# A change to a kernel

A Trainium2 kernel in raw Bass. Each change is traced through the code before it is run; then its result is given, and at the end why.

## The inputs

From the reference program:

~~~python
D_MODEL = 1024
BATCH = 1
SEQ = 512
DEPTH = 2
GRID_W = 64
Q_BLOCK = 128
ROPE_THETA = 10000.0
EPS = 1e-6
N_HEADS_A = 8
N_KV_A = 2
GROUP_A = N_HEADS_A // N_KV_A
HEAD_DIM_A = 64
WIDTH_A = N_HEADS_A * HEAD_DIM_A
N_HEADS_B = 8
Q_LORA = 384
KV_LORA = 256
QK_NOPE = 64
QK_ROPE = 32
V_DIM_B = 64
WIDTH_B = N_HEADS_B * V_DIM_B
IN_SIZES = (WIDTH_A, N_KV_A * HEAD_DIM_A, N_KV_A * HEAD_DIM_A, Q_LORA, KV_LORA, QK_ROPE, D_MODEL, D_MODEL)
IN_COLS = sum(IN_SIZES)
N_MOD = 6
N_EXPERTS = 16
N_GROUPS = 4
EXPERTS_PER_GROUP = N_EXPERTS // N_GROUPS
TOP_K = 2
D_EXPERT = 512
MOE_BLOCK = 128
kernel_name = "hybrid_gqa_mla_grouped_moe_encoder"
_drawn_inputs = setup_inputs
def setup_inputs(seed: int = 0) -> dict:
    key = jax.random.key(seed)
    ks = jax.random.split(key, 22)
    f32 = jnp.float32
    nrm = lambda k, shape, s: jax.random.normal(k, shape, f32) * s
    gain = lambda k, shape: 1.0 + 0.01 * jax.random.normal(k, shape, f32)
    return {
        "x": nrm(ks[0], (BATCH, SEQ, D_MODEL), 1.0),
        "c": nrm(ks[1], (BATCH, D_MODEL), 1.0),
        "w_ada": nrm(ks[2], (DEPTH, D_MODEL, N_MOD * D_MODEL), 0.5 * D_MODEL ** -0.5),
        "b_ada": nrm(ks[3], (DEPTH, N_MOD * D_MODEL), 0.01),
        "norm1": gain(ks[4], (DEPTH, D_MODEL)),
        "w_in": nrm(ks[5], (DEPTH, D_MODEL, IN_COLS), D_MODEL ** -0.5),
        "q_norm_a": gain(ks[6], (DEPTH, HEAD_DIM_A)),
        "k_norm_a": gain(ks[7], (DEPTH, HEAD_DIM_A)),
        "q_a_norm": gain(ks[8], (DEPTH, Q_LORA)),
        "kv_norm": gain(ks[9], (DEPTH, KV_LORA)),
        "w_q_b": nrm(ks[10], (DEPTH, Q_LORA, N_HEADS_B * (QK_NOPE + QK_ROPE)), Q_LORA ** -0.5),
        "w_kv_b": nrm(ks[11], (DEPTH, KV_LORA, N_HEADS_B * (QK_NOPE + V_DIM_B)), KV_LORA ** -0.5),
        "w_proj_a": nrm(ks[12], (DEPTH, WIDTH_A, D_MODEL), WIDTH_A ** -0.5),
        "w_proj_b": nrm(ks[13], (DEPTH, WIDTH_B, D_MODEL), WIDTH_B ** -0.5),
        "w_o": nrm(ks[14], (DEPTH, D_MODEL, D_MODEL), D_MODEL ** -0.5),
        "norm2": gain(ks[15], (DEPTH, D_MODEL)),
        "w_router": nrm(ks[16], (D_MODEL, N_EXPERTS), D_MODEL ** -0.5),
        "router_bias": nrm(ks[17], (N_EXPERTS,), 0.01),
        "w1": nrm(ks[18], (DEPTH, N_EXPERTS, D_MODEL, D_EXPERT), D_MODEL ** -0.5),
        "w3": nrm(ks[19], (DEPTH, N_EXPERTS, D_MODEL, D_EXPERT), D_MODEL ** -0.5),
        "w2": nrm(ks[20], (DEPTH, N_EXPERTS, D_EXPERT, D_MODEL), D_EXPERT ** -0.5),
        "norm_f": gain(ks[21], (D_MODEL,)),
    }
def setup_inputs(seed=0):
    import zlib
    import numpy as np
    out = dict(_drawn_inputs(seed))
    spreads = {}
    factors = {'norm1': 5.885,
     'q_norm_a': 8.0,
     'k_norm_a': 8.0,
     'q_a_norm': 8.0,
     'kv_norm': 8.0,
     'norm_f': 5.486}
    for name, (base, spread) in spreads.items():
        noise = np.random.default_rng([zlib.crc32(name.encode()), seed]).standard_normal(out[name].shape)
        drawn = base * np.exp(spread * noise) if base else spread * noise
        out[name] = __import__('jax').numpy.asarray(drawn.astype(out[name].dtype))
    for name, factor in factors.items():
        out[name] = (out[name] * factor).astype(out[name].dtype)
    return out
~~~

## The kernel

This version passes the check below. Parts that the changes do not touch are left out, as marked.

~~~python
from contextlib import ExitStack
import numpy as np
import concourse.bass as bass
from concourse import mybir
P = 128
D = 1024
SEQ = 512
NT = SEQ // P
NC = D // P
DEPTH = 2
NMOD = 6
GRID_W = 64
THETA = 10000.0
EPS = 1e-6
# ... lines 15 to 26 left out
R = 6
# ... lines 28 to 32 left out
ADA_PRE = 4
NX = 2 * D // P
ADA_IN = 8
TR = 69
# ... lines 37 to 51 left out
RANKED = E - STATIC
def rows_by_rank():
    first, rows = [None] * RANKED, [0] * RANKED
# ... lines 55 to 69 left out
TR_N1, TR_QK, TR_LAT, TR_KR, TR_N2, TR_X0 = 0, 8, 13, 18, 28, 36
TR_MLA = (20, 24)
AW = 2048
# ... lines 73 to 87 left out
def constants():
# ... lines 89 to 97 left out
    for width, cc, cs in ((HD, C_CA, C_SA), (RD, C_CB, C_SB)):
# ... lines 99 to 101 left out
        for at, f in ((cc, np.cos), (cs, np.sin)):
# ... lines 103 to 114 left out
    first, rows = rows_by_rank()
    for p, tiles in enumerate(TILES):
        for j, at, n in tiles:
            if EXPERT_RANK[j] is None:
                c[:, C_ST + STATIC + j] += n
                c[:, C_ST + j] = P * p + min(a for i, a, _ in tiles if i == j)
    c[:, C_BC:C_BC + RANKED] = first
    c[:, C_BC + RANKED:C_BC + 2 * RANKED] = rows
    return c
def trunk(nc, x_in, c_in, w_ada, b_ada, norm1, w_in, q_norm_a, k_norm_a, q_a_norm, kv_norm, w_q_b,
# ... lines 125 to 130 left out
    mod_d = nc.dram_tensor("mod_d", [DEPTH, NMOD * D], f32, kind="Internal").ap()
    xn_d = nc.dram_tensor("xn_d", [SEQ, D], f32, kind="Internal").ap()
    ys_d = nc.dram_tensor("ys_d", [SEQ * 2, D], f32, kind="Internal").ap()
    nx_v = w_ada.rearrange("l (p c) (q n) -> l q p c n", c=NC, n=P)
    mod_v = mod_d.rearrange("l (g q n) -> l g q n", q=4, n=512)
    ada_v = w_ada.rearrange("l (p c) (g n) -> l g p c n", c=NC, n=AW)
# ... lines 137 to 145 left out
    with ExitStack() as ctx:
        def sb(name, shape, dt=f32):
            return ctx.enter_context(nc.sbuf_tensor(name, shape, dt))
        def sem(name):
            return ctx.enter_context(nc.semaphore(name))
        ring = sb("ring", [P, R, 4096])
        x = sb("x", [P, NT, D])
        hT = sb("hT", [P, NC, SEQ])
        reg_a = sb("reg_a", [P, 4096])
        reg_b = sb("reg_b", [P, 5760])
        reg_c = sb("reg_c", [P, 3072])
        reg_d = sb("reg_d", [P, 2560])
        vb = sb("vb", [P, NT, 4 * HD])
        reg_f = sb("reg_f", [P, 2048])
        cst = sb("cst", [P, C_N])
        ones = sb("ones", [P, P])
        gain_qk = sb("gain_qk", [P, 2, HD])
        gain_l = sb("gain_l", [P, 5])
        gain_n = sb("gain_n", [P, 2 * DEPTH, NC])
        mod_c = sb("mod_c", [P, 2, NC])
        bias_c = sb("bias_c", [P, 2, NC])
        wr = sb("wr", [P, NC, E])
# ... lines 168 to 173 stand in the diff
        nmax = sb("nmax", [P, 4])
        lsum = sb("lsum", [P, 4])
        linv = sb("linv", [P, 4])
        cur = sb("cur", [P, 4, NC])
        gain1, gain2 = sb("gain1", [P, NC]), sb("gain2", [P, NC])
        flag_i = sb("flag_i", [1, 1], i32)
        order_i = sb("order_i", [1, RANKED], i32)
        lim = sb("lim", [P, 2, E])
        cond = sb("cond", [P, 2, NC])
        gw = sb("gw", [P, 2, NT])
        table = sb("table", [P, 2 * E], i32)
        cnt_i = sb("cnt_i", [P, E], i32)
        idx = sb("idx", [P, 1], i32)
        idy = sb("idy", [P, 1], i32)
# ... lines 188 to 207 left out
        mod_q = reg_b[:, 5120:5632]
# ... lines 209 to 212 left out
        g1_row, g2_row, nf_row = (reg_c[:, k * D:(k + 1) * D] for k in range(3))
# ... lines 214 to 229 left out
        nx_acc = reg_d[:, 0:2048]
        wo_t = reg_f[:, 0:1024].rearrange("p (b n) -> p b n", b=2)
        sq_j = reg_f[:, 1024:2048]
# ... lines 233 to 257 left out
        def scale2(c):
            return cur[:, 3, c:c + 1]
        def shift2(c):
            return cur[:, 2, c:c + 1]
        def slot(s, a, n):
            if s == R:
                return hT[:, :, :].rearrange("p c n -> p (c n)")[:, 0:a * n].rearrange("p (a n) -> p a n", a=a)
            if s == R + 1:
                return reg_a[:, 0:a * n].rearrange("p (a n) -> p a n", a=a)
            return ring[:, s, 0:a * n].rearrange("p (a n) -> p a n", a=a)
# ... lines 268 to 272 left out
        bank = [ctx.enter_context(nc.psum_tensor(f"bank{k}", [P, 512], f32)) for k in range(8)]
        def branch_bank(j, q):
            return bank[((2, 3), (7, 1))[j % 2][q]]
# ... lines 276 to 287 stand in the diff
        aa_s = sem("ada_piece_multiplied")
        mr_s = sem("mod_rows_ready")
# ... lines 290 to 292 left out
        nu_s = sem("next_piece_summed_over_chunks")
        nm_r = sem("next_mod_psum_ready")
# ... lines 295 to 298 left out
        cur_s = sem("layer_mod_ready")
        w_rdy = [sem(f"slot{k}_loaded") for k in range(R + 2)]
# ... lines 301 to 306 stand in the diff
        xn_s = sem("normed")
        tr_r = sem("transposes_ready")
        tr_e = sem("transposes_read")
# ... lines 310 to 333 left out
        p1_e = sem("gate_product_1_copied")
# ... lines 335 to 337 left out
        m_s = sem("merged")
# ... lines 339 to 377 left out
        def wait(eng, s, value):
            eng.wait_ge(s, value)
            eng.sem_inc(ticks, 1)
        def after(l):
            return nc.s_assert_within(l + 1, 1, DEPTH - 1, skip_runtime_bounds_check_because="inside If(l < DEPTH - 1)")
        def extra_blocks(eng, blocks, tables, body, new_table=None):
            most = eng.value_load(flag_i[0:1, 0:1], min_val=0, max_val=SEQ)
            with eng.If(most > 0):
                with eng.Fori(0, eng.snap((most + (P - 1)) >> 7)) as b:
                    if new_table is not None:
                        new_table(eng.snap(blocks), eng.snap(tables))
                    eng.reg_add(tables, tables, 1)
                    with eng.Fori(0, E) as e:
                        n = eng.value_load(cnt_i[0:1, bass.ds(e, 1)], min_val=0, max_val=SEQ)
                        with eng.If(n > b * P):
                            body(e, eng.snap(blocks))
                            eng.reg_add(blocks, blocks, 1)
# ... lines 395 to 405 stand in the diff
            def load(k, dst_shape, src):
                a, n = dst_shape
                sp.dma_start(slot(k % R, a, n), src).then_inc(w_rdy[k % R], 16)
            def load_z(layer, i):
                at, n = Z_ITEMS[i]
                load(i, (NC, n), in_v[layer, :, :, at:at + n])
# ... lines 412 to 417 stand in the diff
                    c = 2 * (i % 4)
                    load(ADA_ITEM[i], (2, AW), ada_v[l, 1 + i // 4][:, c:c + 2, :])
                def load_pa(k, at):
                    for s in range(2):
                        sp.dma_start(slot(k % R, 4, 512)[s * HD:(s + 1) * HD, :, :], pa_v[l, s][:, :, at:at + 512]).then_inc(w_rdy[k % R], 16)
                def load_heads(k, hf):
                    sp.dma_start(heads_q(k), qb_v[l, :, :, hf * 384:(hf + 1) * 384]).then_inc(w_rdy[k % R], 16)
                    for m in range(2):
                        for c in range(2):
                            sp.dma_start(heads_kv(k)[:, m, c].rearrange("p (h n) -> p h n", h=4),
                                         kvb_v[l, :, c, hf * 512:(hf + 1) * 512].rearrange("p (h m n) -> p m h n", h=4, m=2)[:, m]).then_inc(w_rdy[k % R], 16)
# ... lines 429 to 450 left out
                load(15, (NC, 512), in_v[l, :, :, ZC + D:ZC + D + 512])
                wait(sp, aa_s, l * ADA_IN + 6)
                load_pa(16, 0)
                sp.dma_start(both_proj[:, 1], pb_v[l, :, :, 0:512]).then_inc(w_rdy[16 % R], 16)
                wait(sp, aa_s, l * ADA_IN + 7)
                load(18, (NC, 512), in_v[l, :, :, ZC + 512:ZC + D])
                wait(sp, aa_s, l * ADA_IN + 8)
                load(19, (NC, 512), in_v[l, :, :, ZC + D + 512:ZC + 2 * D])
                wait(sp, p23_r, l * 8 + 4)
                load_pa(20, 512)
                load(21, (4, 512), pb_v[l, :, :, 512:D])
# ... lines 462 to 464 left out
                load(23, (NC, 512), wo_v[l, :, :, 512:D])
                def load_w1(j, e):
                    s = MOE_SLOT[j, 0]
                    sp.dma_start(slot(s, NC, F), w1_v[l * E + e]).then_inc(w_rdy[s], 16)
                def load_w3(j, e):
                    s = MOE_SLOT[j, 1]
                    sp.dma_start(slot(s, NC, F), w3_v[l * E + e]).then_inc(w_rdy[s], 16)
                def load_w2(j, e):
                    s = MOE_SLOT[j, 2]
                    sp.dma_start(slot(s, 4, D), w2_v[l * E + e]).then_inc(w_rdy[s], 16)
# ... lines 475 to 588 left out
                with sp.If(l < DEPTH - 1):
# ... lines 590 to 596 left out
                def body(e, n):
                    wait(sp, ov_free, n + 1)
                    sp.dma_start(slot(3, NC, F), w1_v[l * E + e]).then_inc(ov_w, 16)
                    sp.dma_start(slot(4, NC, F), w3_v[l * E + e]).then_inc(ov_w, 16)
                    sp.dma_start(slot(5, 4, D), w2_v[l * E + e]).then_inc(ov_w, 16)
# ... lines 602 to 613 left out
        def _(pool):
            pool.dma_start(cst[:, :], consts).then_inc(c_in_s, 16)
            pool.memset(ones[:, :], 1.0).then_inc(ones_s, 1)
            pool.dma_start(wr[:, :, :], w_router.rearrange("(p c) e -> p c e", c=NC)).then_inc(c_in_s, 16)
            pool.dma_start(rbias[:, :], router_bias.partition_broadcast(P)).then_inc(c_in_s, 16)
            for w, g in ((0, norm1), (1, norm2)):
# ... lines 620 to 625 stand in the diff
            with pool.Fori(0, DEPTH) as l:
                wait(pool, x2, l * NT + NT)
                pool.dma_start(gain_qk[:, 0, :], q_norm_a[l].partition_broadcast(P)).then_inc(gl_s, 16)
# ... lines 629 to 631 left out
                with pool.If(l < DEPTH - 1):
                    pool.dma_start(bias_c[:, :, :], b_ada[after(l), 0:2 * D].rearrange("(m p c) -> p m c", m=2, c=NC)).then_inc(nb_s, 16)
                for g in range(2):
                    if g == 0:
                        wait(pool, tr_r, l * TR + (TR_LAT + 5))
                    pool.dma_start(mod_q[0:P:32, :], b_ada_v[l, 1 + g]).then_inc(mb_s, 16)
                    wait(pool, mr_s, l * 2 + (g + 1))
                    pool.dma_start(mod_v[l, 1 + g], mod_q[0:P:32, :]).then_inc(mod_st, 16)
                    wait(pool, mod_st, l * 32 + (g * 16 + 16))
                pool.dma_start(cur[:, 2:4, :], mod_d[l, 3 * D:5 * D].rearrange("(m p c) -> p m c", m=2, c=NC)).then_inc(cur2_ld, 16)
                b11, b12 = hT[:, 0:4, 0:256], hT[:, 0:4, 256:512]
                b21, b22 = hT[:, 4:8, 0:256], hT[:, 4:8, 256:512]
# ... lines 644 to 651 left out
                pool.dma_start(g1_row, mod_d[l, 2 * D:3 * D].partition_broadcast(P)).then_inc(row_ld, 16)
                pool.dma_start(g2_row, mod_d[l, 5 * D:6 * D].partition_broadcast(P)).then_inc(row_ld, 16)
# ... lines 654 to 658 left out
                def gather(p):
                    b = p % 2
                    if p >= 2:
                        wait(pool, tr_r, l * TR + (TR_X0 + 2 if p == 2 else TR_X0 + 3 * (p - 2) + 1))
# ... lines 663 to 670 left out
                wait(pool, x1, l * 8 + 8)
# ... lines 672 to 678 left out
                def body(e, n):
# ... lines 680 to 689 left out
                    pool.sem_inc(ov_free, 1)
# ... lines 691 to 696 left out
                pool.sem_inc(ov_all, 1)
        @block.scalar
        def _(act):
            A = act.activation
            act.wait_ge(cond_in, 16)
            A(cond[:, 1, :], cond[:, 0, :], ACT.Sigmoid).then_inc(cond_e, 1)
            act.wait_ge(clr_s, 1)
            act.dma_start(mod_q[0:P:32, :], b_ada_v[0, 0]).then_inc(b_in, 16)
# ... lines 705 to 707 left out
            def square(base, t):
                if t >= 1:
                    act.wait_ge(sq_s, base * NT + t)
                A(sq_j, x[:, t, :], ACT.Square, accum_out=ssq[:, t:t + 1]).then_inc(sq_s, 1)
# ... lines 712 to 719 stand in the diff
                        ins = A(hT[:, cc, t * P:(t + 1) * P], bank[(g0 + k) % 2][:, c * P:(c + 1) * P], ACT.Identity,
                                scale=scale(cc), bias=shift(cc))
                    ins.then_inc(tr_e, 1)
            def evac(l, g, dst, **kw):
                act.wait_ge(tr_r, l * TR + (g + 1))
                A(dst, bank[g % 2][0:dst.shape[0], 0:SEQ], ACT.Identity, **kw).then_inc(tr_e, 1)
            def warm_root(n):
# ... lines 727 to 730 left out
                A(warm[:, :], ones[:, 0:1], ACT.Sqrt).then_inc(wm_s, 1)
            warm_root(0)
            with act.Fori(0, DEPTH) as l:
                warm_root(l + 1)
                for t in range(NT):
                    act.wait_ge(x2, l * NT + (t + 1))
                    square(l * 2, t)
# ... lines 738 to 740 left out
                    modulated(l, TR_N1, t, scale1, shift1)
                for i, (at, n) in enumerate(Z_ITEMS):
                    if i == 2:
                        for t in range(NT):
# ... lines 745 to 747 left out
                            A(zsq[:, t % 2, :], z[:, t, 0:640], ACT.Square).then_inc(zsq_s, 1)
                        act.wait_ge(zms_s, l * 2 + 1)
                        A(stz[:, :, 0:10], stz[:, :, 0:10], ACT.Sqrt).then_inc(zrt_s, 1)
                    for t in range(NT):
# ... lines 752 to 754 left out
                        if i == 1:
                            A(va[:, t, :], src[:, P:2 * P], ACT.Copy)
                            A(z[:, t, at:at + P], src[:, 0:P], ACT.Copy).then_inc(z_e, 1)
                        elif i == 0:
                            A(z[:, t, 0:512].rearrange("p (j s d) -> p s j d", s=2, j=4),
                              src[:, :].rearrange("p (s j d) -> p s j d", s=2, j=4), ACT.Copy).then_inc(z_e, 1)
                        else:
                            A(z[:, t, at:at + n], src[:, 0:n], ACT.Copy).then_inc(z_e, 1)
                        if i == 3:
# ... lines 764 to 768 left out
                            A(reg_f[:, 0:QL], z[:, t, Z_QL:Z_QL + QL], ACT.Square, accum_out=stz[:, t, 10:11])
                            A(reg_f[:, QL:QL + KVL], z[:, t, Z_KVL:Z_KVL + KVL], ACT.Square, accum_out=stz[:, t, 11:12]).then_inc(zl_s, 1)
                act.wait_ge(zms_s, l * 2 + 2)
                A(stz[:, :, 10:12], stz[:, :, 10:12], ACT.Sqrt).then_inc(zrt_s, 1)
# ... lines 773 to 776 left out
                for c in range(5):
                    evac(l, TR_LAT + c, (qlT[:, c, :] if c < 3 else kvlT[:, c - 3, :]), scale=gain_l[:, c:c + 1])
                def attend(u0, n, probT):
                    for k in range(n + 1):
                        if k < n:
                            u = u0 + k
                            for h in range(2):
# ... lines 784 to 787 left out
                                A(prob[:, u % 2, h, :], bank[4 + at][:, :], ACT.Exp, bias=nmax[:, at:at + 1],
                                  accum_out=lsum[:, at:at + 1]).then_inc(ex_s, 1)
                        if k >= 1:
                            u = u0 + k - 1
                            for h in range(2):
# ... lines 793 to 795 left out
                                A(probT[u % 2][:, h, :, :], bank[2 + h][:, :], ACT.Copy).then_inc(pt_e, 1)
                attend(0, 16, probT_a)
                for hf in range(2):
                    for g in range(2 * NT):
                        if hf == 0 and g == NT:
                            for k in range(2):
                                act.wait_ge(tr_r, l * TR + (TR_KR + 2))
                                A(kbT[HD:KD, 2 * k:2 * k + 2, :], bank[0][0:RD, :].unsqueeze(1).broadcast_to([RD, 2, SEQ]), ACT.Copy).then_inc(tr_e, 1)
                        act.wait_ge(nat_r, l * 16 + (hf * 8 + g + 1))
                        src = bank[4 + g % 2]
                        if g < NT:
                            A(qn[:, g, :, :], src[:, 0:384], ACT.Copy, scale=float(KD) ** -0.5).then_inc(nat_e, 1)
                        elif g < NT + 2:
                            h = 2 * (g - NT)
                            A(kbT[0:HD, h, :], src[0:HD, :], ACT.Copy)
                            A(kbT[0:HD, h + 1, :], src[HD:P, :], ACT.Copy).then_inc(nat_e, 1)
                        else:
                            t = 2 * (g - NT - 2)
                            A(vb[:, t:t + 2, :], src[:, :].rearrange("p (t n) -> p t n", t=2), ACT.Copy).then_inc(nat_e, 1)
# ... lines 815 to 817 left out
                def next_piece(q):
                    with act.If(l < DEPTH - 1):
                        if q:
                            wait(act, nu_s, l * NX + q)
                        act.dma_start(nx_w, nx_v[after(l), q]).then_inc(nl_s, 16)
                wait(act, o_e, l * UNITS + UNITS)
                for j in range(NC):
# ... lines 825 to 828 left out
                    A(sg_m[:, j % 2, 0, 0:256], bank[4][:, 0:256], ACT.Copy).then_inc(p1_e, 1)
                    act.wait_ge(gb_s, l * NC + (j + 1))
                    A(sg_m[:, j % 2, 1, :], sg_m[:, j % 2, 1, :], ACT.Sigmoid)
                    act.wait_ge(ga_s, l * NC + (j + 1))
                    A(sg_m[:, j % 2, 0, :], sg_m[:, j % 2, 0, :], ACT.Sigmoid).then_inc(sig_s, 1)
# ... lines 834 to 843 stand in the diff
                    for k in range(2):
                        act.wait_ge(tr_r, g + (k + 1))
                        for c in range(4):
                            cc = 4 * k + c
                            ins = A(xsT[:, b, cc, :], bank[(p0 + k) % 2][:, c * P:(c + 1) * P], ACT.Identity,
                                    scale=scale2(cc), bias=shift2(cc))
                        ins.then_inc(tr_e, 1)
                def expert(e, p, g, last=False):
                    act.wait_ge(h1_r, l * PASSES + e + 1)
                    A(sg_e, bank[4][:, :], ACT.Sigmoid).then_inc(sge_s, 1)
# ... lines 854 to 856 left out
                    act.wait_ge(tr_r, gu + 1)
                    A(uT[:, :, :], bank[p][:, :], ACT.Copy).then_inc(tr_e, 1)
                tokens_out(l * TR + TR_X0, 0, 0)
                for e in range(PASSES):
                    expert(e, e % 2, l * TR + (TR_X0 + 2 + 3 * e), last=e == PASSES - 1)
                def body(e, n):
                    for k in range(2):
                        act.wait_ge(ov_t, n * 3 + (k + 1))
                        for c in range(4):
                            cc = 4 * k + c
                            ins = A(xsT[:, 0, cc, :], bank[k][:, c * P:(c + 1) * P], ACT.Identity,
                                    scale=scale2(cc), bias=shift2(cc))
                        ins.then_inc(ov_te, 1)
                    act.wait_ge(ov_h, n * 2 + 1)
                    A(sg_e, bank[4][:, :], ACT.Sigmoid).then_inc(ov_g, 1)
                    act.wait_ge(ov_t, n * 3 + 3)
                    A(uT[:, :, :], bank[0][:, :], ACT.Copy).then_inc(ov_te, 1)
                wait(act, fl_s, l + 1)
                extra_blocks(act, n_ov, n_tab, body)
            warm_root(DEPTH + 1)
            for t in range(NT):
                act.wait_ge(x2, DEPTH * NT + t + 1)
                square(2 * DEPTH, t)
                root(2 * DEPTH, t)
        @block.vector
        def _(v):
            TT, TS, STT = v.tensor_tensor, v.tensor_scalar, v.scalar_tensor_tensor
            n_ov, n_tab = v.alloc_register("extra_blocks_dve"), v.alloc_register("extra_tables_dve")
            v.reg_mov(n_ov, 0)
# ... lines 886 to 901 stand in the diff
            def scaled(base, t):
                v.wait_ge(rt_s, base * NT + (t + 1))
                v.reciprocal(rstd[:, t:t + 1], ssq[:, t:t + 1])
                v.drain()
                return TS(xn[:, t, :], x[:, t, :], rstd[:, t:t + 1], None, ALU.mult).then_inc(xn_s, 1)
            def combine_first(layer, t):
                v.wait_ge(cg_s[t], layer * 16 + 16)
                STT(x[:, t, :], cy[t][:, 0, :], gw[:, 0, t:t + 1], x[:, t, :], ALU.mult, ALU.add)
            def combine_second(t):
                v.drain()
                STT(x[:, t, :], cy[t][:, 1, :], gw[:, 1, t:t + 1], x[:, t, :], ALU.mult, ALU.add).then_inc(x2, 1)
            def combine(layer, t):
                combine_first(layer, t)
# ... lines 915 to 924 left out
            with v.Fori(0, DEPTH) as l:
                v.tensor_copy(gain2[:, :], gain_n[:, bass.ds(l + DEPTH, 1), :].rearrange("p o c -> p (o c)"))
                v.tensor_copy(gain1[:, :], gain_n[:, bass.ds(l, 1), :].rearrange("p o c -> p (o c)"))
# ... lines 928 to 940 stand in the diff
                        v.tensor_copy(cur[:, 0:2, :], mod_c[:, :, :])
                        v.drain()
# ... lines 943 to 948 stand in the diff
                    v.tensor_reduce(stz[:, t, 0:10], zsq[:, t % 2, :].rearrange("p (h n) -> p h n", n=HD), X, ALU.add).then_inc(zst_s, 1)
                v.drain()
                TS(stz[:, :, 0:10], stz[:, :, 0:10], 1.0 / HD, EPS, ALU.mult, ALU.add).then_inc(zms_s, 1)
                v.wait_ge(gl_s, l * 64 + 64)
                TS(gain_qk[:, 0, :], gain_qk[:, 0, :], float(HD) ** -0.5, None, ALU.mult)
# ... lines 954 to 968 left out
                TS(stz[:, :, 10:11], stz[:, :, 10:11], 1.0 / QL, EPS, ALU.mult, ALU.add)
                TS(stz[:, :, 11:12], stz[:, :, 11:12], 1.0 / KVL, EPS, ALU.mult, ALU.add).then_inc(zms_s, 1)
# ... lines 971 to 973 left out
                for t in range(NT):
                    TS(z[:, t, Z_QL:Z_QL + QL], z[:, t, Z_QL:Z_QL + QL], stz[:, t, 10:11], None, ALU.mult)
                    ins = TS(z[:, t, Z_KVL:Z_KVL + KVL], z[:, t, Z_KVL:Z_KVL + KVL], stz[:, t, 11:12], None, ALU.mult)
# ... lines 977 to 983 left out
                def mod_rows(g):
                    v.wait_ge(aa_s, l * ADA_IN + (4 * g + 4))
                    v.wait_ge(mb_s, l * 32 + (16 * g + 16))
                    TT(mod_q, bank[0][:, :], mod_q, ALU.add).then_inc(mr_s, 1)
                def weight_sum(j, i):
                    item = 14 + 4 * (j // 4)
                    if j % 4 == 0 and i == 0:
                        for k in (item, item + 1):
                            v.wait_ge(w_rdy[k % R], l * (16 * slot_total(k % R)) + 16 * (PRE[k % R] + slot_loads(k)))
                    f = slice((j % 4) * P, (j % 4 + 1) * P)
                    wa, wb = slot(item % R, NC, 512)[:, :, f], slot((item + 1) % R, NC, 512)[:, :, f]
# ... lines 995 to 1006 left out
                def attend(u0, n, pairs):
                    for k in range(n + 3):
                        if 1 <= k < n + 1:
                            u = u0 + k - 1
                            for h in range(2):
# ... lines 1012 to 1015 left out
                                TS(prob[:, u % 2, h, :], prob[:, u % 2, h, :], linv[:, at:at + 1], None, ALU.mult).then_inc(pn_s, 1)
# ... lines 1017 to 1041 left out
                def next_sum(q):
                    with v.If(l < DEPTH - 1):
                        dst = nx_acc[:, q * P:(q + 1) * P]
                        v.wait_ge(nl_s, l * (16 * NX) + 16 * (q + 1))
                        TS(dst, nx_w[:, 0, :], cond[:, 0, 0:1], None, ALU.mult)
                        for c in range(1, NC):
                            v.drain()
# ... lines 1049 to 1055 stand in the diff
                    TT(part[:, 0], bank[0][:, 0:256], ga[:, 0:256], ALU.add)
                    v.drain()
                    TT(part[:, 1], bank[0][:, 256:512], part[:, 0], ALU.add)
# ... lines 1059 to 1062 left out
                       part[:, 1:2].broadcast_to([P, 2, 256]), ALU.add).then_inc(gb_s, 1)
                    v.wait_ge(p23_r, l * NC + (j + 1))
                    TT(ga, bank[5][:, :], ga, ALU.add).then_inc(ga_s, 1)
# ... lines 1066 to 1071 stand in the diff
                    v.wait_ge(yb_r, l * NC + (j + 1))
                    TT(gb, branch_bank(j, 1)[:, :], gb, ALU.mult)
                    v.drain()
                    TT(mT[:, j, :], mT[:, j, :], sg_m[:, j % 2, 1, :], ALU.add).then_inc(m_s, 1)
                    next_sum(2 * j + 1)
                v.wait_ge(row_ld, l * 48 + 48)
                for k in range(8):
                    t, n = k // 2, k % 2
                    v.wait_ge(wo_r, l * 8 + (k + 1))
                    TT(wo_t[:, k % 2, :], wo_bank(k)[:, :], g1_row[:, n * 512:(n + 1) * 512], ALU.mult)
                    v.drain()
# ... lines 1083 to 1090 stand in the diff
                    TT(dst[:, :, 0:2, 1], b[:, :, 0:2], b[:, :, 2:4], ALU.is_ge)
                    TT(dst[:, :, 2:4, 1], b[:, :, 2:4], b[:, :, 0:2], ALU.is_gt)
                    TT(dst[:, :, 0:1, 2], b[:, :, 0:1], b[:, :, 3:4], ALU.is_ge)
# ... lines 1094 to 1108 left out
                TS(either, wins, float(EG - 2), None, ALU.is_ge)
                for k in range(2):
                    TS(first_two[:, k, :], wins, float(EG - 1 - k), None, ALU.is_equal)
# ... lines 1112 to 1166 left out
                def take_table(n, tokens_done, rows_done):
# ... lines 1168 to 1170 left out
                    TS(table[:, n:2 * n], bank[2][:, n:2 * n], float(NONE), None, ALU.add).then_inc(rows_done, 1)
# ... lines 1172 to 1189 left out
                with v.If(l < DEPTH - 1):
                    v.wait_ge(nb_s, l * 16 + 16)
                    v.wait_ge(nm_r, l + 1)
# ... lines 1193 to 1234 left out
                def new_table(n, m):
# ... lines 1236 to 1238 left out
                    TS(row_k, row_k, -float(P), None, ALU.add)
# ... lines 1240 to 1250 left out
            for t in range(NT + 1):
                if t < NT:
                    combine(DEPTH - 1, t)
                if t:
                    u = t - 1
                    mean_square(2 * DEPTH, u)
                    v.wait_ge(rt_s, 2 * DEPTH * NT + (u + 1))
                    v.reciprocal(rstd[:, u:u + 1], ssq[:, u:u + 1])
# ... lines 1259 to 1261 left out
        def _(pe):
# ... lines 1263 to 1267 left out
            def columns():
                for c in range(NC):
                    for h in range(2):
# ... lines 1271 to 1290 stand in the diff
                def transposes(g, srcs, rows=P):
                    if g >= 2:
                        pe.wait_ge(tr_e, l * TR + (g - 1))
                    for t, src in enumerate(srcs):
                        ins = pe.transpose(bank[g % 2][0:rows, t * P:(t + 1) * P], src, ident)
                    ins.then_inc(tr_r, 1)
                def norm_transposes(g0, n0, t):
                    pe.wait_ge(xn_s, l * 2 * NT + (n0 + t + 1))
                    xv = xn[:, t, :].rearrange("p (q c) -> p c q", c=NC)
# ... lines 1300 to 1305 stand in the diff
                    for t in range(NT):
                        k = i * NT + t
                        if k >= 4:
                            pe.wait_ge(z_e, l * 16 + (k - 3))
                        for c in range(NC):
                            if i == 0 and c == 5 and t + 1 < NT:
                                norm_transposes(TR_N1, 0, t + 1)
                            if i == 0 and c % 4 == 0:
                                pe.wait_ge(tr_e, l * TR + (TR_N1 + 2 * t + c // 4 + 1))
                            ins = pe.matmul(bank[2 + k % 4][:, 0:n], hT[:, c, t * P:(t + 1) * P], w[:, c, :],
# ... lines 1316 to 1325 left out
                pe.wait_ge(tr_e, l * TR + TR_KR)
                def mod_part(i):
                    weights(ADA_ITEM[i])
                    if i == 4:
                        pe.wait_ge(mr_s, l * 2 + 1)
                    ada_product(slot(ADA_ITEM[i] % R, 2, AW), i).then_inc(aa_s, 1)
                def heads_product(hf, g):
                    item = (8, 11)[hf]
                    q_w, kv_w = heads_q(item), heads_kv(item)
                    if g == 0:
                        weights(item)
# ... lines 1337 to 1355 left out
                def gate_product(j, bk, half, w, tokens):
                    for c in range(4):
                        ins = pe.matmul(bank[bk][:, half * 256:(half + 1) * 256], w[:, c, :], tokens[:, c, :], start=c == 0, stop=c == 3)
                    return ins
                def gate_weights(j):
                    item = 14 + 4 * (j // 4)
                    f = slice((j % 4) * P, (j % 4 + 1) * P)
                    wa, wb = slot(item % R, NC, 512)[:, :, f], slot((item + 1) % R, NC, 512)[:, :, f]
                    return wa[:, 0:4], wa[:, 4:8], wb[:, 0:4], wb[:, 4:8]
                b11, b21 = hT[:, 0:4, 0:256], hT[:, 4:8, 0:256]
                b22_12, b22 = hT[:, 0:4, 256:512], hT[:, 4:8, 256:512]
                def first_products(j):
                    if j % 4 == 0:
                        weights(14 + 4 * (j // 4))
                        weights(15 + 4 * (j // 4))
# ... lines 1371 to 1435 left out
                for hf in range(2):
                    for g in range(2, 2 * NT):
                        if hf == 0 and g == NT:
                            pe.wait_ge(mr_s, l * 2 + 2)
                            pe.wait_ge(lat_s, l * 2 + 2)
                            for t in range(NT):
                                ins = pe.transpose(bank[0][0:RD, t * P:(t + 1) * P], kr[:, t, :], ident)
                                if t % 2:
                                    ins.then_inc(tr_r, 1)
                        if g == 2 * NT - 1:
                            pe.wait_ge(tr_e, l * TR + TR_MLA[hf])
# ... lines 1447 to 1452 left out
                    def mla_keys(k, h):
                        if k % NT == 0:
                            pe.wait_ge(tr_e, l * TR + (TR_MLA[hf] + 2 * (k // NT) + h + 1))
# ... lines 1456 to 1463 left out
                for j in range(NC):
# ... lines 1465 to 1469 left out
                    for q in range(2):
                        if j == 0 and q == 0:
                            pe.wait_ge(tr_e, l * TR + TR_N2)
                            pe.wait_ge(o_e, l * UNITS + UNITS)
                        branch_product(j, q)
                def logits(t):
                    for c in range(NC):
                        if c % 4 == 0:
                            pe.wait_ge(tr_e, l * TR + (TR_N2 + 2 * t + c // 4 + 1))
# ... lines 1479 to 1488 stand in the diff
                    for c in range(NC):
                        if k == 0 and c in (0, NC - 1):
# ... lines 1491 to 1494 left out
                    if n == 0 and t >= 1:
                        norm_transposes(TR_N2, NT, t - 1)
                    if n == 1 and t >= 1:
# ... lines 1498 to 1503 stand in the diff
                for t in range(NT):
# ... lines 1505 to 1510 stand in the diff
                            pe.wait_ge(slots_done, l * (2 * NT) + (q + 1))
                        for w in (0, 2):
                            ins = pe.matmul(bank[2][:, 0:2 * n], slot_of[:, q, :], per_token[:, q, w:w + 2, :].rearrange("p w n -> p (w n)"),
# ... lines 1514 to 1527 stand in the diff
                        pe.wait_ge(tr_e, g + (k - 1))
                        for c in range(4):
                            ins = pe.transpose(bank[(p0 + k) % 2][:, c * P:(c + 1) * P], xv[:, 4 * k + c, :], ident)
                        ins.then_inc(tr_r, 1)
                def up(tokens, w1s, w3s, s1, s3):
                    for s, bk, done in ((w1s, 4, s1), (w3s, 5, s3)):
                        w = slot(s, NC, F)
                        for c in range(NC):
                            ins = pe.matmul(bank[bk][:, :], tokens[:, c, :], w[:, c, :], start=c == 0, stop=c == NC - 1)
                        ins.then_inc(done, 1)
                def down(s, done):
                    w = slot(s, 4, D)
# ... lines 1540 to 1548 left out
                def loaded(j, m):
                    s = MOE_SLOT[j, m]
                    pe.wait_ge(w_rdy[s], l * (16 * slot_total(s)) + 16 * moe_loads(j, m))
                def places(p):
                    return sorted({j for j, at, n in TILES[p]})
                def up_tiles(p, m, bk, c):
                    for j, at, n in TILES[p]:
                        ins = pe.matmul(bank[bk][at:at + n, :], xsT[:, p % 2, c, at:at + n], slot(MOE_SLOT[j, m], NC, F)[:, c, :],
                                        start=c == 0, stop=c == NC - 1)
                    return ins
                def down_tiles(p):
                    for j in places(p):
                        loaded(j, 2)
                    for h in range(2):
                        for c in range(4):
                            for j, at, n in TILES[p]:
                                ins = pe.matmul(bank[6 + h][at:at + n, :], uT[:, c, at:at + n],
                                                slot(MOE_SLOT[j, 2], 4, D)[:, c, h * 512:(h + 1) * 512], start=c == 0, stop=c == 3)
                        ins.then_inc(y_r, 1)
                pe.wait_ge(xg_s[0], l * (16 * gathers(0)) + 16)
                token_transposes(l * TR + TR_X0, 0, 0)
                for p in range(PASSES):
                    g = l * TR + (TR_X0 + 2 + 3 * p)
                    pe.wait_ge(tr_e, g - 1)
                    for m, done in ((0, h1_r), (1, h3_r)):
                        for j in places(p):
                            loaded(j, m)
                        for c in range(NC):
                            if p == 0 and c == 4:
                                pe.wait_ge(tr_e, g)
# ... lines 1579 to 1583 left out
                    if p >= 1:
                        pe.wait_ge(tr_e, g)
# ... lines 1586 to 1590 left out
                    pe.wait_ge(tr_e, gu - 1)
                    hidden_transposes(p % 2).then_inc(tr_r, 1)
                pe.wait_ge(tr_e, l * TR + TR)
# ... lines 1594 to 1629 left out
~~~

## The check

Each version is built for the chip and then run in the instruction-level simulator with its race detector on. The run must end, and the outputs must be finite and agree with the reference within bounds. A version can fail by a data race, a semaphore race, a deadlock, NaN or inf, wrong values, a read of memory that it has not written, or a refusal by the build. The simulator fills memory that was never written with NaN and refuses most reads of bytes that still belong to an earlier tile.

## Change 1, to the kernel above

~~~diff
--- before.py
+++ after.py
@@ -168,6 +168,7 @@
         rbias = sb("rbias", [P, E])
         kr = sb("kr", [P, NT, RD])
         ssq = sb("ssq", [P, NT])
+        ssq_h = sb("ssq_h", [P, 1])
         warm = sb("warm", [P, 1])
         rstd = sb("rstd", [P, NT])
         stz = sb("stz", [P, NT, 12])
@@ -276,12 +277,13 @@
         def wo_bank(k):
             return bank[4 + k % 4]
         c_in_s = sem("consts_loaded")
-        x_in_s = sem("x_loaded")
+        x_in_s = [sem("first_block_of_x_loaded"), sem("rest_of_x_loaded")]
         cond_in = sem("cond_loaded")
         cond_s = sem("cond_ready")
         ones_s = sem("ones_ready")
         cond_e = sem("cond_sigmoid")
         b_in = sem("ada_bias_loaded")
+        ah_s = sem("last_first_mod_piece_second_half_loaded")
         ada_ps = sem("ada_psum_ready")
         ada_ev = sem("ada_psum_read")
         clr_s = sem("first_mod_tiles_cleared")
@@ -301,6 +303,7 @@
         x2 = sem("x_after_moe")
         x1 = sem("x_after_mixer")
         sq_s = sem("square_sums")
+        sqh_s = sem("square_sum_of_first_half")
         wm_s = sem("root_table_loaded")
         ms_s = sem("mean_squares")
         rt_s = sem("roots")
@@ -395,11 +398,15 @@
         @block.sync
         def _(sp):
             sp.dma_start(cond[:, 0, :], c_in[0].rearrange("(p c) -> p c", c=NC)).then_inc(cond_in, 16)
-            for r in range(ADA_PRE):
+            def load_x(t):
+                sp.dma_start(x[:, t, :], x_in[0, t * P:(t + 1) * P, :]).then_inc(x_in_s[min(t, 1)], 16)
+            for r in range(ADA_PRE - 1):
                 sp.dma_start(slot(r, 2, AW), ada_v[0, 0][:, 2 * r:2 * r + 2, :]).then_inc(w_rdy[r], 16)
                 if r == 1:
-                    for t in range(NT):
-                        sp.dma_start(x[:, t, :], x_in[0, t * P:(t + 1) * P, :]).then_inc(x_in_s, 16)
+                    load_x(0)
+            r = ADA_PRE - 1
+            sp.dma_start(slot(r, 2, AW)[:, 0, :], ada_v[0, 0][:, 2 * r, :]).then_inc(w_rdy[r], 16)
+            sp.dma_start(slot(r, 2, AW)[:, 1, :], ada_v[0, 0][:, 2 * r + 1, :]).then_inc(ah_s, 16)
             n_ov, n_tab = sp.alloc_register("extra_blocks_sp"), sp.alloc_register("extra_tables_sp")
             sp.reg_mov(n_ov, 0)
             sp.reg_mov(n_tab, 0)
@@ -412,6 +419,9 @@
             for i in range(3):
                 wait(sp, ada_ps, i + 1)
                 load_z(0, i)
+                if i == 0:
+                    for t in range(1, NT):
+                        load_x(t)
             wait(sp, ada_ps, ADA_PRE)
             with sp.Fori(0, DEPTH) as l:
                 def load_ada(i):
@@ -620,6 +630,10 @@
                 pool.dma_start(gain_n[:, w * DEPTH:(w + 1) * DEPTH, :], g.rearrange("l (p c) -> p l c", c=NC)).then_inc(c_in_s, 16)
             wait(pool, ones_s, 1)
             wait(pool, c_in_s, 16 * 5)
+            wait(pool, x_in_s[0], 16)
+            pool.sem_inc(x2, 1)
+            wait(pool, x_in_s[1], 16 * (NT - 1))
+            pool.sem_inc(x2, NT - 1)
             n_ov, n_tab = pool.alloc_register("extra_blocks_pool"), pool.alloc_register("extra_tables_pool")
             pool.reg_mov(n_ov, 0)
             pool.reg_mov(n_tab, 0)
@@ -712,8 +726,8 @@
             def root(base, t):
                 act.wait_ge(ms_s, base * NT + (t + 1))
                 A(ssq[:, t:t + 1], ssq[:, t:t + 1], ACT.Sqrt).then_inc(rt_s, 1)
-            def modulated(l, g0, t, scale, shift):
-                for k in range(2):
+            def modulated(l, g0, t, scale, shift, chunks=2):
+                for k in range(chunks):
                     act.wait_ge(tr_r, l * TR + (g0 + 2 * t + k + 1))
                     for c in range(4):
                         cc = 4 * k + c
@@ -834,10 +848,17 @@
                     next_piece(2 * j + 1)
                 act.wait_ge(cur2_s, l + 1)
                 for t in range(NT):
-                    act.wait_ge(x1, l * 8 + 2 * (t + 1))
-                    square(l * 2 + 1, t)
+                    if t == NT - 1:
+                        act.wait_ge(sq_s, (l * 2 + 1) * NT + t)
+                        act.wait_ge(x1, l * 8 + 2 * t + 1)
+                        A(sq_j[:, 0:512], x[:, t, 0:512], ACT.Square, accum_out=ssq_h[:, 0:1]).then_inc(sqh_s, 1)
+                        act.wait_ge(x1, l * 8 + 2 * t + 2)
+                        A(sq_j[:, 512:D], x[:, t, 512:D], ACT.Square, accum_out=ssq[:, t:t + 1]).then_inc(sq_s, 1)
+                    else:
+                        act.wait_ge(x1, l * 8 + 2 * (t + 1))
+                        square(l * 2 + 1, t)
                     root(l * 2 + 1, t)
-                    modulated(l, TR_N2, t, scale2, shift2)
+                    modulated(l, TR_N2, t, scale2, shift2, chunks=1 if t == NT - 1 else 2)
                 act.wait_ge(lg_r, l + 1)
                 A(reg_f[:, 0:64], bank[2][:, 0:64], ACT.Sigmoid).then_inc(sc_s, 1)
                 def tokens_out(g, b, p0):
@@ -886,16 +907,12 @@
             v.reg_mov(n_tab, 0)
             v.sem_inc(ov_free, 1)
             v.memset(mod_q, 0.0)
-            v.memset(bank[0][:, :], 0.0).then_inc(clr_s, 1)
+            v.memset(bank[5][:, :], 0.0).then_inc(clr_s, 1)
             v.wait_ge(cond_e, 1)
             TT(cond[:, 0, :], cond[:, 0, :], cond[:, 1, :], ALU.mult).then_inc(cond_s, 1)
-            v.wait_ge(x_in_s, 16 * NT)
-            v.sem_inc(x2, NT)
             v.wait_ge(c_in_s, 16 * 5)
             v.tensor_copy(lim[:, :, 0:STATIC], cst[:, C_ST:C_ST + 2 * STATIC].rearrange("p (m e) -> p m e", m=2))
             v.wait_ge(b_in, 16)
-            v.wait_ge(ada_ps, ADA_PRE)
-            TT(mod_q, bank[0][:, :], mod_q, ALU.add).then_inc(ada_ev, 1)
             def mean_square(base, t):
                 v.wait_ge(sq_s, base * NT + (t + 1))
                 TS(ssq[:, t:t + 1], ssq[:, t:t + 1], 1.0 / D, EPS, ALU.mult, ALU.add).then_inc(ms_s, 1)
@@ -928,13 +945,15 @@
                 with v.If(l > 0):
                     combine(l - 1, 0)
                 for t in range(NT):
-                    if t + 1 < NT:
+                    if 0 < t and t + 1 < NT:
                         with v.If(l > 0):
                             combine_first(l - 1, t + 1)
                     mean_square(l * 2, t)
                     scaled(l * 2, t)
                     if t == 0:
                         with v.If(l < 1):
+                            v.wait_ge(ada_ps, ADA_PRE)
+                            TT(mod_q, bank[5][:, :], mod_q, ALU.add).then_inc(ada_ev, 1)
                             v.wait_ge(col_r, 1)
                             v.tensor_copy(mod_c[:, :, :].rearrange("p m c -> p (m c)"), bank[4][:, 0:2 * NC])
                         v.drain()
@@ -943,6 +962,8 @@
                         STT(cur[:, 1, :], cur[:, 1, :], 1.0, gain1[:, :], ALU.add, ALU.mult).then_inc(cur_s, 1)
                     if t + 1 < NT:
                         with v.If(l > 0):
+                            if t == 0:
+                                combine_first(l - 1, 1)
                             combine_second(t + 1)
                 for t in range(NT):
                     v.wait_ge(zsq_s, l * NT + (t + 1))
@@ -1049,7 +1070,6 @@
                             ins = STT(dst, nx_w[:, c, :], cond[:, 0, c:c + 1], dst, ALU.mult, ALU.add)
                         ins.then_inc(nu_s, 1)
                 for j in range(NC):
-                    next_sum(2 * j)
                     ga, gb = sg_m[:, j % 2, 0, :], sg_m[:, j % 2, 1, :]
                     v.wait_ge(p1_e, l * NC + (j + 1))
                     v.wait_ge(p67_r, l * NC + (j + 1))
@@ -1066,6 +1086,7 @@
                     if j + 1 < NC:
                         for i in range(4):
                             weight_sum(j + 1, i)
+                    next_sum(2 * j)
                     v.wait_ge(sig_s, l * NC + (j + 1))
                     v.wait_ge(ya_r, l * NC + (j + 1))
                     TT(mT[:, j, :], branch_bank(j, 0)[:, :], ga, ALU.mult)
@@ -1083,8 +1104,23 @@
                     xs = x[:, t, n * 512:(n + 1) * 512]
                     TT(xs, xs, wo_t[:, k % 2, :], ALU.add).then_inc(x1, 1)
                     if n == 1:
-                        mean_square(l * 2 + 1, t)
+                        if t == NT - 1:
+                            v.wait_ge(sqh_s, l + 1)
+                            TS(ssq_h[:, 0:1], ssq_h[:, 0:1], 1.0 / D, EPS, ALU.mult, ALU.add)
+                            v.drain()
+                            v.wait_ge(sq_s, (l * 2 + 1) * NT + (t + 1))
+                            TS(ssq[:, t:t + 1], ssq[:, t:t + 1], 1.0 / D, ssq_h[:, 0:1], ALU.mult, ALU.add).then_inc(ms_s, 1)
+                        else:
+                            mean_square(l * 2 + 1, t)
                         scaled(l * 2 + 1, t)
+                v.wait_ge(tr_r, l * TR + (TR_N2 + 2 * NT))
+                t = NT - 1
+                for c in range(4):
+                    if c == 3:
+                        v.wait_ge(tr_e, l * TR + (TR_N2 + 2 * t + 1))
+                    ins = TS(hT[:, 4 + c, t * P:(t + 1) * P], bank[(TR_N2 + 1) % 2][:, c * P:(c + 1) * P],
+                             scale2(4 + c), shift2(4 + c), ALU.mult, ALU.add)
+                ins.then_inc(tr_e, 1)
                 def beats(dst, b):
                     TT(dst[:, :, 0:3, 0], b[:, :, 0:3], b[:, :, 1:4], ALU.is_ge)
                     TT(dst[:, :, 3:4, 0], b[:, :, 3:4], b[:, :, 0:1], ALU.is_gt)
@@ -1271,20 +1307,20 @@
                         ins = pe.matmul(bank[4][h * 64:(h + 1) * 64, c:2 * NC:NC], mod_q[:, c:512:NC], ident[:, 32 * h:P:64],
                                         start=True, stop=True)
                 ins.then_inc(col_r, 1)
-            def ada_product(w, i):
+            def ada_product(w, i, bk=0, half=None):
                 for cc in range(2):
                     c = 2 * (i % 4) + cc
+                    if cc == 1 and half is not None:
+                        pe.wait_ge(half, 16)
                     for q in range(4):
-                        ins = pe.matmul(bank[0][32 * q:32 * q + 1, :], cond[:, 0, c:c + 1], w[:, cc, q * 512:(q + 1) * 512],
+                        ins = pe.matmul(bank[bk][32 * q:32 * q + 1, :], cond[:, 0, c:c + 1], w[:, cc, q * 512:(q + 1) * 512],
                                         start=c == 0, stop=c == NC - 1)
                 return ins
             pe.wait_ge(clr_s, 1)
-            for r in range(ADA_PRE):
+            for r in range(ADA_PRE - 1):
                 pe.wait_ge(w_rdy[r], 16)
-                ada_product(slot(r, 2, AW), r).then_inc(ada_ps, 1)
+                ada_product(slot(r, 2, AW), r, 5).then_inc(ada_ps, 1)
             pe.wait_ge(c_in_s, 16 * 5)
-            pe.wait_ge(ada_ev, 1)
-            columns()
             with pe.Fori(0, DEPTH) as l:
                 def weights(k):
                     pe.wait_ge(w_rdy[k % R], l * (16 * slot_total(k % R)) + 16 * (PRE[k % R] + slot_loads(k)))
@@ -1300,6 +1336,11 @@
                     for k in range(2):
                         transposes(g0 + 2 * t + k, [xv[:, 4 * k + c, :] for c in range(4)])
                 norm_transposes(TR_N1, 0, 0)
+                with pe.If(l < 1):
+                    pe.wait_ge(w_rdy[ADA_PRE - 1], 16)
+                    ada_product(slot(ADA_PRE - 1, 2, AW), ADA_PRE - 1, 5, ah_s).then_inc(ada_ps, 1)
+                    pe.wait_ge(ada_ev, 1)
+                    columns()
                 for i, (at, n) in enumerate(Z_ITEMS):
                     weights(i)
                     w = slot(i, NC, n)
@@ -1479,10 +1520,12 @@
                         ins = pe.matmul(bank[2][:, t * E:(t + 1) * E], hT[:, c, t * P:(t + 1) * P], wr[:, c, :],
                                         start=c == 0, stop=c == NC - 1)
                     return ins
-                weights(22)
-                weights(23)
                 for k in range(8):
                     t, n = k // 2, k % 2
+                    if k < 2:
+                        weights(22 + k)
+                    if k == 0:
+                        pe.wait_ge(p1_e, l * NC + NC)
                     if k >= 4:
                         pe.wait_ge(x1, l * 8 + (k - 3))
                     w = slot((22 + n) % R, NC, 512)
@@ -1498,6 +1541,18 @@
                         logits(t - 1)
                 norm_transposes(TR_N2, NT, NT - 1)
                 logits(NT - 1).then_inc(lg_r, 1)
+                def next_mod(first, end):
+                    with pe.If(l < DEPTH - 1):
+                        if first == 0:
+                            pe.wait_ge(nu_s, l * NX + NX)
+                            pe.wait_ge(x1, l * 8 + 8)
+                        for i in range(first, end):
+                            m, c = i // NC, i % NC
+                            ins = pe.matmul(bank[7][:, i:i + 1], nx_acc[:, m * D + c:(m + 1) * D:NC],
+                                            ones[:, 0:1], start=True, stop=True)
+                        if end == 2 * NC:
+                            ins.then_inc(nm_r, 1)
+                next_mod(0, 5)
                 pe.wait_ge(oh_s, l + 1)
                 def before(t, n):
                     return ra_b[:, t * E:(t + 1) * E].unsqueeze(1).broadcast_to([P, n, E])
@@ -1505,6 +1560,7 @@
                     pe.matmul(bank[3][:, (t + 1) * E:(NT + 1) * E], ones_b, before(t, NT - t), start=t == 0, stop=False)
                 pe.matmul(bank[3][:, E:NT * E], utri_b, ra_b[:, E:NT * E], start=False, stop=True)
                 pe.matmul(bank[3][:, 0:E], utri_b, ra_b[:, 0:E], start=True, stop=True).then_inc(rk_r, 1)
+                next_mod(5, 2 * NC)
                 def slot_table(n, per_token, slots_done, done):
                     for q in range(2 * NT):
                         if slots_done is not None:
@@ -1514,14 +1570,6 @@
                                             start=q == 0 and w == 0, stop=q == 2 * NT - 1 and w == 2)
                     ins.then_inc(done, 1)
                 slot_table(PASSES, chosen, ds_s, tp_r)
-                with pe.If(l < DEPTH - 1):
-                    pe.wait_ge(nu_s, l * NX + NX)
-                    pe.wait_ge(x1, l * 8 + 8)
-                    for m in range(2):
-                        for c in range(NC):
-                            ins = pe.matmul(bank[7][:, m * NC + c:m * NC + c + 1], nx_acc[:, m * D + c:(m + 1) * D:NC],
-                                            ones[:, 0:1], start=True, stop=True)
-                    ins.then_inc(nm_r, 1)
                 def token_transposes(g, p0, b, first=False):
                     xv = xg[:, b, :].rearrange("p (q c) -> p c q", c=NC)
                     for k in range(2):
~~~

### Trace

1. The diff in order.
   - `ssq_h` [P,1] is added, 4 bytes per partition.
   - `x_in_s` becomes two semaphores; `ah_s` and `sqh_s` are new.
   - Sync loads x block 0 early and blocks 1 to 3 after `load_z(0, 0)`. ADA slot 3 arrives in halves, on `w_rdy[3]` and `ah_s`.
   - Pool takes over the first increments of `x2` (1, then 3).
   - `modulated` gains `chunks`. Scalar splits the last square after the mixer.
   - Vector clears bank 5 instead of bank 0 and moves the add into `mod_q` into the loop. It also delays `combine_first(l - 1, 1)`, moves `next_sum(2 * j)`, and evacuates the last transpose group into hT.
   - PE moves the first ADA products to bank 5 and runs the fourth product and `columns()` inside `If(l < 1)`. It relaxes `weights(23)`, adds a `p1_e` wait, and splits the next-layer products as `next_mod`.

2. Does the startup close a cycle? PE runs three products, r = 0..2, which raise `ada_ps` to 3. Sync needs `ada_ps` 1, 2, 3 for `load_z(0, 0..2)`, and block 1 to 3 loads come after value 1. Pool waits `x_in_s[0]` 16 and adds 1 to `x2`. Scalar waits `x2` ≥ 1, squares, and Vector runs `mean_square` and `scaled(0, 0)`, now with no `ada_ps` wait before them. That gives `xn_s` 1, so PE's `norm_transposes(TR_N1, 0, 0)` runs; g = 0 and 1 have no `tr_e` wait. PE then makes `ada_ps` 4, Vector adds and raises `ada_ev`, PE runs `columns()`, and Vector passes `col_r`. Sync's `wait(sp, ada_ps, ADA_PRE)` passes. There is no cycle.

3. Are the x counts and increments sound? `x_in_s[1]` receives 3 × 16 = 48 and Pool waits 48, the full total, so no partial DMA sum can satisfy it. `x2` reaches 4 from Pool. Vector's first increment of `x2` is in layer 1, behind Scalar's `x2` ≥ 4 wait, its square and `sq_s`. Two engines raise it, but in a fixed order. Vector reads x in `scaled` only after `rt_s`, which descends from Scalar's `x2` wait.

4. Is slot 3 read early? Chunk c = 6 follows `w_rdy[3]` 16, and c = 7 follows `pe.wait_ge(half, 16)` on `ah_s`. The halves are `ada_v[0, 0][:, 6, :]` and `[:, 7, :]`, as c needs. `w_rdy[3]` still gains exactly 16, so `PRE` stays true. Later loads into slot 3 come after `ada_ps` 4, which rides on the last matmul.

5. Bank 5 and bank 0. The matmuls write rows 0, 32, 64 and 96 only; the full-bank read needs the rest written, and `v.memset(bank[5][:, :], 0.0)` does it before `clr_s`. `columns()` contracts all 128 rows of `mod_q`, which are zeros plus zeros elsewhere. Bank 0 lost its memset, and `mod_rows` reads all of it. The norm transposes write four 128-column blocks on 128 partitions of bank 0 first, so every byte is written and finite; only rows 0:P:32 are stored. The first z-product into bank 5 is k = 3, after PE's own `ada_ev` wait. The z-product into bank 4 at k = 2 follows `tr_e`. Scalar's first evacuation uses `scale1`, whose readiness is `cur_s`, after Vector's copy of bank 4; the line with that wait is left out.

6. `mod_q` now stays live while `xn[:, 0]` is written. Does `xn` overlap it? The view of `xn` is left out. In the old order Vector also wrote `xn[:, 0]` without waiting `col_r` while PE could still be reading `mod_q`, and that version passed the race detector, so the two are disjoint. Pool's reload of `mod_q` waits `tr_r` at TR_LAT + 5, after `columns()` in PE's program order.

7. Combine: at t = 0, `combine_first(l-1, 1)` now precedes `combine_second(1)`; at t = 1 and 2 blocks 2 and 3 get their firsts. Each block gets one of each, and `combine_second` drains in between.

8. The split square, l = 0. x1 = 7 after k = 6, which finishes x[:, 3, 0:512]; Scalar's first half waits `2 * 3 + 1` = 7. The second half waits 8. Vector, after k = 7, waits `sqh_s` 1, forms h/D + EPS, drains, waits `sq_s` 4 + 4 = 8, and forms s/D plus that. The sum is the full mean square with EPS once. The pointer scalar `ssq_h` has the explicit `v.drain()` after its write, which answers the stale-scalar hazard the Trainium skill's VectorE page measures for back-to-back operations. Layer 1's rewrite of `ssq_h` lies behind `x2` and the whole chain.

9. The shared `tr_e`, l = 0. Scalar's t = 3 does only k = 0, g = 34, giving 35. Vector waits `tr_r` 36, reads bank 29 % 2 = 1, which g = 35 used, and writes hT chunks 4..7. Could its increment land before Scalar's and let PE pass c = 0 on a wrong 35? At c == 3 Vector waits `tr_e` 28 + 6 + 1 = 35, so its own makes 36. PE's logits wait 35 at c = 0 and 36 at c = 4. Scalar's next increment, 37, follows token transposes issued after those logits. `token_transposes` at k = 1 reuses bank 1 only after 36.
   Before Vector waits for `tr_r` 36 it has issued `scaled(…, 3)`, so PE's transposes can proceed, and Scalar's t = 2 gives the 34 needed for g = 35. Scalar waits `lg_r` afterwards, and Vector does not depend on `lg_r` there. `scale2` and `shift2` are ordered by Scalar's `cur2_s` wait before the squares Vector waited on. Both are fp32 [P,1], with one tensor input from PSUM, a legal operand set.

10. `next_sum(2j)` moved below the weight sums. Scalar loads piece 2j+1 after `nu_s` 2j+1, at the end of its j; Vector's sum 2j precedes its `sig_s` wait and needs only piece 2j. The line issuing piece 2j is left out. The old Vector summed it before anything that feeds `gb_s`, so Scalar must issue it before its `gb_s` wait; no cycle. For j = 0, 4 and 7 the sums stay in order q = 0..15.

11. PE output projection. `weights(22)` gates k = 0 and `weights(23)` gates k = 1; n = 0 and 1 read slots 4 and 5 accordingly. Relaxing the second wait leaves k = 0 writing bank 4 earlier; Scalar's last read of bank 4 rides `p1_e` = 8(l+1), which is the added wait. Banks 5 to 7 come at k = 1..3. Inside k = 0 there are waits at c = 0 and NC - 1 whose lines are left out, probably on `m_s`; their cover cannot be checked in print.

12. `next_mod`. It waits `nu_s` 16 and `x1` 8, so nx_acc is complete and Vector has finished reading bank 7 for k = 7. Indices 0..4 and then 5..15 cover columns 0..15 once. Each is a single `start=True` matmul in its own column, and by the Trainium skill's PSUM page `first_mm` clears only bits, so earlier columns keep their data. `nm_r` rises once, with the second part. Banks 2 and 3 in between are untouched by it.

13. Space: `ssq_h` is tiny, and the total depends on the left-out `C_N`. Three more semaphores are added; the total is left out.

14. Weighing: no fault was found. The riskiest new access is Vector's write of hT chunks 4..7 with an increment of the shared `tr_e`, closed by `v.wait_ge(tr_e, l * TR + (TR_N2 + 2 * t + 1))`. The residual doubt is the unseen bank cover at k = 0 of the output projection, which would be a race. The forecast is that the version passes.

Verdict before the run: it passes the check (chance of passing: 83 in 100).

### Result

The version passed the check. It also gave the right result on a Trainium2 chip.

## Why change 1 passed

A near version failed with a data race:

~~~text
PsumBankConflict: PSUM bank conflict (core 0): PE WRITE(bank4) and the earlier Activation READ(bank4) both use PSUM bank 4, partitions 0-31, and nothing orders them: the earlier instruction is Activation instruction #283 and engine PE is only synchronized with Activation instructions through #280.
Prior Instruction I-2442 : ACT Activation wait:S[gate_products_1_ready]>=R[Activation_tmp_2439] out=[dt.float32@reg_f_set+1024:[[2048, 128], [1, 256]]] in=[dt.float32@bank4_set:[[512, 128], [1, 256]], 0, 1, 0] func=ActivationFunctionType.Copy  update:S[gate_product_1_copied]++1
[cut]
~~~

From that version to this one:

~~~diff
--- before.py
+++ after.py
@@ -1525,4 +1525,6 @@
                     if k < 2:
                         weights(22 + k)
+                    if k == 0:
+                        pe.wait_ge(p1_e, l * NC + NC)
                     if k >= 4:
                         pe.wait_ge(x1, l * 8 + (k - 3))
~~~

The easiest place to break was bank 4 at the start of the output projection. Both `weights(22)` and `weights(23)` used to precede the loop. Now `weights(22 + k)` holds k = 0 for item 22 only, while `wo_bank(0)` is `bank[4]`, which Scalar reads in `A(sg_m[:, j % 2, 0, 0:256], bank[4][:, 0:256], ACT.Copy).then_inc(p1_e, 1)`.

That copy raises `p1_e` once per j, so the last of `NC` = 8 copies in layer l brings it to `l * NC + NC`. PE waits exactly that value at k = 0, before its first write.

The near version lacks only those two lines. Its message shows PE writing bank 4 against an earlier Activation Copy of 256 columns, instruction #283, whose update is `gate_product_1_copied`; PE was synchronized only through #280. The message does not print the PE instruction; it is likely the k = 0 projection matmul.

The rule is in the message (one bank, nothing ordering the two). The PSUM page of the Trainium skill agrees: two engines on one bank and quadrant collide, and the bank must be semaphore-guarded. In the kernel before the change, the `weights(23)` that stood ahead of the loop likely gave this order through the load of item 23, whose own waits are left out. The near version on a chip: not run.

The trace in hindsight. Step 11 decided it: it saw that relaxing the second wait let k = 0 write bank 4 earlier, and that Scalar's last read rides `p1_e` at 8(l+1), the added wait.

Step 14 ranked Vector's hT write as riskiest; the near version's failure was at bank 4. Its remaining doubt, bank cover at k = 0, is settled by the near version's message and this pass in the simulator. The correct chip run is separate evidence.

Step 11's "probably on `m_s`" was a guess at left-out lines. Step 6 inferred the disjointness of `xn` and `mod_q` from the earlier version's pass, and step 10 inferred where Scalar issues piece 2j; both rest on unprinted lines.

To carry over. When a weight-load wait is moved later in a loop, check whether it also ordered the first PSUM write after another engine's last read of that bank, and that a wait that covers that last read, such as one on that reader's final count, stands before the write.
